# A change to a kernel

A Trainium2 kernel in Tile for eight cores. Each change is traced through the code before it is run; then its result is given, and at the end why.

## The inputs

From the reference program:

~~~python
D_MODEL = 1024
BATCH = 1
SEQ = 512
DEPTH = 1
GDN_H = 4
GDN_DK = 128
GDN_DV = 128
GDN_W = GDN_H * GDN_DV
CONV_W = 4
CHUNK = 64
SB_H = 4
SB_D = 128
SB_W = SB_H * SB_D
Q_BLOCK = 128
MEM_H = 4
MEM_D = 128
MEM_W = MEM_H * MEM_D
N_MEM = 256
N_BRANCH = 3
D_FF = 4 * D_MODEL
EPS = 1e-6
IN_SIZES = (3 * GDN_W, GDN_W, GDN_H, GDN_H, 3 * SB_W, MEM_W, N_BRANCH * D_MODEL)
D_IN = sum(IN_SIZES)
kernel_name = "hybrid_gdn_stickbreak_memxattn_gated_merge"
_drawn_inputs = setup_float32
def setup_float32(seed: int = 0) -> dict:
    key = jax.random.key(0)
    ks = jax.random.split(key, 24)
    f32 = jnp.float32
    nrm = lambda k, shape, scale: jax.random.normal(k, shape, f32) * scale
    gain = lambda k, n: 1.0 + 0.02 * jax.random.normal(k, (DEPTH, n), f32)
    dt = jnp.exp(jax.random.uniform(ks[5], (DEPTH, GDN_H), f32, np.log(1e-3), np.log(1e-1)))
    return {
        "x": nrm(ks[0], (BATCH, SEQ, D_MODEL), 1.0),
        "mem": nrm(ks[1], (BATCH, N_MEM, D_MODEL), 1.0),
        "norm1_g": gain(ks[2], D_MODEL),
        "w_in": nrm(ks[3], (DEPTH, D_MODEL, D_IN), D_MODEL ** -0.5),
        "conv_w": nrm(ks[4], (DEPTH, CONV_W, 3 * GDN_W), CONV_W ** -0.5),
        "a_log": jnp.log(jax.random.uniform(ks[6], (DEPTH, GDN_H), f32, 1.0, 16.0)),
        "dt_bias": jnp.log(jnp.expm1(dt)),
        "gdn_norm_g": gain(ks[7], GDN_DV),
        "sb_q_norm_g": gain(ks[8], SB_D),
        "sb_k_norm_g": gain(ks[9], SB_D),
        "mem_norm_g": gain(ks[10], D_MODEL),
        "w_mem_kv": nrm(ks[11], (DEPTH, D_MODEL, 2 * MEM_W), D_MODEL ** -0.5),
        "mem_q_norm_g": gain(ks[12], MEM_D),
        "mem_k_norm_g": gain(ks[13], MEM_D),
        "w_br_gdn": nrm(ks[14], (DEPTH, GDN_W, D_MODEL), GDN_W ** -0.5),
        "w_br_sb": nrm(ks[15], (DEPTH, SB_W, D_MODEL), SB_W ** -0.5),
        "w_br_mem": nrm(ks[16], (DEPTH, MEM_W, D_MODEL), MEM_W ** -0.5),
        "w_o": nrm(ks[17], (DEPTH, D_MODEL, D_MODEL), D_MODEL ** -0.5),
        "norm2_g": gain(ks[18], D_MODEL),
        "w_up": nrm(ks[19], (DEPTH, D_MODEL, D_FF), D_MODEL ** -0.5),
        "w_down": nrm(ks[20], (DEPTH, D_FF, D_MODEL), D_FF ** -0.5),
    }
def setup_float32(seed=0):
    import zlib
    import numpy as np
    out = dict(_drawn_inputs(seed))
    spreads = {}
    factors = {'norm1_g': 4.036,
     'gdn_norm_g': 21.83,
     'sb_q_norm_g': 32.046,
     'sb_k_norm_g': 27.096,
     'mem_norm_g': 8.0,
     'mem_q_norm_g': 8.0,
     'mem_k_norm_g': 8.0,
     'norm2_g': 12.304}
    for name, (base, spread) in spreads.items():
        noise = np.random.default_rng([zlib.crc32(name.encode()), seed]).standard_normal(out[name].shape)
        drawn = base * np.exp(spread * noise) if base else spread * noise
        out[name] = __import__('jax').numpy.asarray(drawn.astype(out[name].dtype))
    for name, factor in factors.items():
        out[name] = (out[name] * factor).astype(out[name].dtype)
    return out
def setup_inputs():
    return {k: jnp.asarray(v).astype(jnp.bfloat16) for k, v in setup_float32(0).items()}
~~~

## The kernel

This version passes the check below. Parts that the changes do not touch are left out, as marked.

~~~python
from contextlib import ExitStack
from concourse import mybir
import concourse.bass as bass
BF = mybir.dt.bfloat16
F32 = mybir.dt.float32
A = mybir.ActivationFunctionType
ALU = mybir.AluOpType
EPS = 1e-6
CORES = ("core_a", "core_b", "hbm")
GROUPS = [list(range(8))]
def input_shard_spec():
    col = (None, None, CORES)
    return {
        "w_br_gdn": col,
        "w_br_sb": col,
        "w_br_mem": col,
        "w_o": col,
        "w_up": col,
        "w_down": (None, CORES, None),
    }
def kernel(tc, ins, outs):
    nc = tc.nc
    V, S, G, T = nc.vector, nc.scalar, nc.gpsimd, nc.tensor
# ... lines 24 to 28 left out
    ds = bass.ds
    I = lambda r: getattr(r, "ins", r)
# ... lines 31 to 46 left out
    ):
        def sb(shape, dt, name, tag=None):
            return P.tile(shape, dt, name=name, tag=tag or name)
        def tmp(n, dt, name):
            kind = "b" if dt == BF else "f"
            size = 512 if n > 256 else 256
            t_ = W.tile([128, size], dt, name=name, tag=f"{kind}{size}")
            return t_[:, 0:n]
        def tmp4(dt, name):
            return tmp(512, dt, name).rearrange("p (c s) -> p c s", c=4)
        def acc():
            return PA.tile([128, 512], F32, name="acc", tag="acc")
        def aux():
            return PA.tile([128, 512], F32, name="aux", tag="aux")
        def auxb():
            return PA.tile([128, 512], BF, name="auxb", tag="aux")
        def gdn(i):
            return PB.tile([128, 512], F32, name=f"gdn{i}", tag=f"gdn{i}")
# ... lines 65 to 80 left out
        def wcol(base, name):
            t_ = sb([128, 8, 128], BF, name, tag={"wk": "t2c", "wv": "t2d", "wq": "t2e"}.get(name, name))
            nc.sync.dma_start(out=t_[:], in_=w_in[:, ds(base + h * 128, 128)].rearrange("(k p) c -> p k c", p=128))
            return t_
        onesf = sb([128, 128], F32, "onesf")
        V.memset(onesf[:], 1.0)
        warm = W.tile([128, 512], BF, name="warm", tag="b512")
# ... lines 88 to 98 left out
        def sel(out_, in_, pattern, op, base, cm):
            G.affine_select(out=out_, in_=in_, pattern=pattern, compare_op=op, fill=0.0, base=base, channel_multiplier=cm)
        ident = sb([128, 128], BF, "ident")
# ... lines 102 to 104 left out
        triub = sb([128, 128], BF, "triub")
# ... lines 106 to 111 left out
        for n, m in enumerate((1, 2, 4, 8, 16, 32, 64)):
# ... lines 113 to 118 left out
            else:
                t_ = W.tile([128, 64], BF, name=f"bdt{m}", tag="bdt", bufs=2)
# ... lines 121 to 125 left out
        def colvec(src, n, name):
            t_ = sb([128, n], BF, name)
            nc.sync.dma_start(out=t_[:], in_=src.rearrange("(k p) -> p k", p=128))
            return t_
        wskv = sb([128, 8, 2, 128], BF, "wskv")
        wqq = sb([128, 8, 2, 128], BF, "wqq")
        wmkv = sb([128, 8, 2, 128], BF, "wmkv")
        wg = sb([128, 8, 3, 128], BF, "wg")
        def wpart(dst, src, off):
            nc.sync.dma_start(out=dst, in_=src[:, ds(off, 128)].rearrange("(k p) c -> p k c", p=128))
# ... lines 136 to 145 left out
        wq = wcol(0, "wq")
        skg = colvec(ins["sb_k_norm_g"][0], 1, "skg")
        sqg = colvec(ins["sb_q_norm_g"][0], 1, "sqg")
        mqg = colvec(ins["mem_q_norm_g"][0], 1, "mqg")
        gng = colvec(ins["gdn_norm_g"][0], 1, "gng")
        n2g = sb([128, 1], BF, "n2g")
        nc.sync.dma_start(out=n2g[:], in_=ins["norm2_g"][0, ds(pid * 128, 128)].unsqueeze(1))
        mkg = colvec(ins["mem_k_norm_g"][0], 1, "mkg")
        wpart(wg[:, :, 2, :], w_in, 4104 + 2 * 1024 + pid * 128)
        wz = wcol(1536, "wz")
# ... lines 156 to 160 left out
        held = sb([1, 2], BF, "held")
        def hold_loads(i, t_, fn):
            gate_ = nc.sync.dma_start(out=held[:, i:i + 1], in_=t_[0:1, 0:1])
            with tc.issue_after(I(gate_)):
                fn()
        def mid_loads():
            for i in (1, 0):
                wpart(wg[:, :, i, :], w_in, 4104 + i * 1024 + pid * 128)
            nc.sync.dma_start(out=xo[:], in_=x[:, ds(pid * 128, 128)].rearrange("(t p) c -> p t c", p=128))
            for t_, nm in zip(wbr, ("w_br_gdn", "w_br_sb", "w_br_mem")):
                nc.sync.dma_start(out=t_[:], in_=ins[nm][0].rearrange("(k p) c -> p k c", p=128))
            nc.sync.dma_start(out=wo[:], in_=ins["w_o"][0].rearrange("(k p) c -> p k c", p=128))
        def end_loads():
            for i in range(4):
                nc.sync.dma_start(out=wup[:, 2 * i:2 * i + 2, :], in_=ins["w_up"][0][i * 256:(i + 1) * 256, :].rearrange("(k p) c -> p k c", p=128))
            for i in range(4):
                nc.sync.dma_start(out=wdn[:, i, :], in_=ins["w_down"][0][i * 128:(i + 1) * 128, :])
        sh = {n: sb(v_[0], v_[1], n) for n, v_ in shared_shapes.items() if v_}
        cc = ctx.enter_context(tc.collective(replica_groups=GROUPS, shared_outs=[t_[:] for t_ in sh.values()], sems=len(shared_shapes)))
        sh.update(skn=sh["x1a0"], svn=sh["x1a1"], mkvn=sh["mixa0"])
        AG = "R p f -> S p R f"
        def bcast(name, src, pat=AG, kind="repeat"):
            s_ = cc.sems[sid[name]]
            inc = cc.remote_dma_broadcast_einops(sh[name][:], src, remote_sem=s_, **{kind: pat})
            cc.wait_inc(s_, inc, acquire=[sh[name][:]])
        def rstd(dst, src, eps=None):
            S.activation(dst, src, A.Ln, bias=epst[:, 0:1])
            return S.activation(dst, dst, A.Exp, scale=-0.5)
        class Norm:
            def __init__(self, src, t, gb, dT, nm, both_v=False):
                self.src, self.t, self.gb, self.dT, self.nm, self.both_v = src, t, gb, dT, nm, both_v
            def load(self):
                t = self.t
                self.ssq = sb([128, 1], F32, f"{self.nm}ssq{t}")
                junk = W.tile([128, 1024], BF, name="junk", tag="junk", bufs=1)
                self.xg = W.tile([128, 1024], BF, name="xg", tag="xg", bufs=2)
                S.activation(junk[:], self.src[:, t, :], A.Square, scale=1.0 / 32, accum_out=self.ssq[:])
                V.tensor_mul(self.xg[:], self.src[:, t, :], self.gb[:])
                rstd(self.ssq[:], self.ssq[:])
                self.dg = sb([128, 128], BF, f"{self.nm}dg{t}")
                V.tensor_scalar(self.dg[:], ident[:], self.ssq[:], None, op0=ALU.mult)
            def trans(self, banks):
                self.ps = banks
                for hf in range(2):
                    for k in range(4):
                        kk_ = hf * 4 + k
                        T.matmul(self.ps[hf][:, k * 128:(k + 1) * 128], lhsT=self.xg[:, kk_ * 128:(kk_ + 1) * 128], rhs=self.dg[:], start=True, stop=True)
            def evac(self):
                t = self.t
                for hf in range(2):
                    o_ = self.dT[:, hf * 4:hf * 4 + 4, t * 128:(t + 1) * 128]
                    i_ = self.ps[hf][:].rearrange("p (k s) -> p k s", k=4)
                    if hf or self.both_v:
                        self.last_v = V.tensor_copy(o_, i_)
                    else:
                        self.last_s = S.copy(o_, i_)
        def proj(ps, w, rhs, n):
            for k in range(8):
                mm = T.matmul(ps, lhsT=w[:, k, :], rhs=rhs[:, k, :], start=(k == 0), stop=(k == 7))
            return mm
        hT = sb([128, 8, 512], BF, "hT")
# ... lines 222 to 225 left out
        def tile_proj(t):
            ts = slice(t * 128, (t + 1) * 128)
            for k in range(8):
                T.matmul(abv[:, t, :], lhsT=hT[:, k, ts], rhs=wab[:, k, :], start=(t == 0 and k == 0), stop=(t == 3 and k == 7), skip_group_check=True)
            for k in range(8):
                T.matmul(kps[:, ts], lhsT=wk[:, k, :], rhs=hT[:, k, ts], start=(t == 0 and k == 0), stop=(t == 3 and k == 7), skip_group_check=True)
        ET = mybir.EngineType
        with tc.manual_schedule(engines={ET.PE, ET.Activation, ET.DVE}):
# ... lines 234 to 248 left out
            tile_proj(3)
        def ownv(a):
            return a.rearrange("p (i two) -> p i two", two=2)[:, :, ds(par, 1)].squeeze(2)
        after_start = ExitStack()
        after_start.enter_context(tc.issue_after(I(xn[3].last_s)))
        after_start.enter_context(tc.issue_after(I(xn[3].last_v)))
        dw = sb([128, 3, 4, 128], BF, "dw", tag="t3")
        cwf = sb([128, 3, 4], F32, "cwf")
# ... lines 257 to 259 left out
        hTo = sb([128, 8, 256], BF, "hTo")
        G.tensor_copy(hTo[:].unsqueeze(3), hT[:].rearrange("p k (i two) -> p k i two", two=2)[:, :, :, ds(par, 1)])
        mn = Norm(mt, 0, mgb, sb([128, 8, 128], BF, "mT"), "m")
        mn.xg = W.tile([128, 1024], BF, name="xg", tag="xg", bufs=2)
# ... lines 264 to 271 left out
        hp = tc.high_priority
        last_tanh = []
        tbl = []
        def after_tanh(fn):
            if not tbl:
                with ExitStack() as es:
                    for lt in last_tanh:
                        es.enter_context(tc.issue_after(I(lt)))
                    tbl.append(S.preload_act_table_set("natural_log_exp_and_others"))
            with tc.issue_after(I(tbl[0])):
                return fn()
        def flat(a):
            return a[:].rearrange("p c s -> p (c s)")
        def bc(col):
            return col.unsqueeze(2).to_broadcast([128, 4, 128])
        def silu2(ps, n, name):
            th = tmp(n, BF, name + "th")
            with tc.issue_after(I(lnsp)):
                last_tanh.append(S.activation(th, ps, A.Tanh, scale=0.5))
            o = sb([128, n], BF, name + "o")
            V.scalar_tensor_tensor(o[:], th, 1.0, ps, op0=ALU.add, op1=ALU.mult)
            return o
        def silu2e(ps, n, name):
            sg = tmp(n, F32, name + "sg")
            S.activation(sg, ps, A.Exp, scale=-1.0)
            V.tensor_scalar(sg, sg, 1e30, None, op0=ALU.min)
            after_tanh(lambda: S.activation(sg, sg, A.Ln, bias=1.0))
            S.activation(sg, sg, A.Exp, scale=-1.0)
            o = sb([128, n], BF, name + "o")
            V.scalar_tensor_tensor(o[:], sg, 2.0, ps, op0=ALU.mult, op1=ALU.mult)
            return o
        def conv_pre(ps, name, own=False):
            pre = W.tile([128, 520], BF, name=name + "pre", tag="pre", bufs=2)
            V.memset(pre[:, 0:3], 0.0)
            S.copy(pre[:, ds(3 - par, 512)] if own else pre[:, 3:515], ps)
            return pre
        def conv_mm(cp, pre, i, j, own=False):
            if own:
                view = pre[:, 0:516].rearrange("p (i two) -> p i two", two=2)
                T.matmul(cp[:, 0:256], lhsT=dw[:, i, j, :], rhs=view[:, j // 2:j // 2 + 256, j % 2], start=(j == 0), stop=(j == 3))
            else:
                T.matmul(cp[:], lhsT=dw[:, i, j, :], rhs=pre[:, j:j + 512], start=(j == 0), stop=(j == 3))
        def rstd2(ap):
            with hp():
                G.tensor_scalar(ap, ap, EPS, None, op0=ALU.add)
                G.tensor_tensor(ap, ap, mhalf[:, 0:1].to_broadcast(list(ap.shape)), op=ALU.pow)
        def to_T(pt, blks, gain, name):
            n = len(blks)
            for i, b in enumerate(blks):
                T.transpose(pt[:, i * 128:(i + 1) * 128], b, ident[:])
            o = sb([128, n * 128], BF, name)
            S.activation(o[:], pt[:, 0:n * 128], A.Copy, scale=gain)
            return o
        R = {"ln": [], "late": [], "fin": False}
        def accb():
            return PA.tile([128, 512], BF, name="accb", tag="acc")
        def sumsq(blks, name):
            ssq = sb([128, len(blks)], F32, name)
            for n, b in enumerate(blks):
                jk = tmp(128, BF, "jk")
                S.activation(jk, b, A.Square, scale=128 ** -0.5, accum_out=ssq[:, n:n + 1])
            return ssq
        def gate(i, bank=None):
            gp = acc() if bank is None else gdn(bank)
            for k in range(8):
                T.matmul(gp[:], lhsT=wg[:, k, i, :], rhs=hT[:, k, :], start=(k == 0), stop=(k == 7))
                if k < 7:
                    yield
            gt = sb([128, 512], F32, f"gate{i}", tag=("wz", "mt", "wmkv")[i])
            gpv = gp[:].rearrange("p (i two) -> p two i", two=2)
            gtv = gt[:].rearrange("p (two i) -> p two i", two=2)
            def evac():
                with ExitStack() as es:
                    for l_ in R["ln"]:
                        es.enter_context(tc.issue_after(I(l_)))
                    S.activation(gtv, gpv, A.Tanh, scale=0.5)
                R[f"gate{i}"] = gt
            if R["fin"]:
                evac()
            else:
                R["late"].append(evac)
            yield
        pend = []
        def later(n, fn):
            pend.append([n, fn])
        def tick():
            due = [p_ for p_ in pend if p_[0] <= 0]
            pend[:] = [p_ for p_ in pend if p_[0] > 0]
            for p_ in pend:
                p_[0] -= 1
            for _, fn in due:
                fn()
        mixp = [None, None]
        def branch(n, i):
            for p in range(2):
                yp = aux()
                for hh in range(4):
                    R["last_mm"] = T.matmul(yp[:, 0:256], lhsT=wbr[i][:, hh, :], rhs=sh[f"rcv{i}"][:, 2 * hh + p, :], start=(hh == 0), stop=(hh == 3))
                    if hh == 1:
                        yield
                gy = sb([128, 256], F32, f"gy{i}{p}", tag="BM%d" % (1 << (2 * i + p)))
                gt = R[f"gate{i}"][:, p * 256:(p + 1) * 256]
                V.scalar_tensor_tensor(gy[:], gt, 1.0, yp[:, 0:256], op0=ALU.add, op1=ALU.mult)
                if n:
                    dst = sb([128, 256], F32, f"mx{i}{p}", tag=("BM64", "LW")[p]) if n == 1 else sb([128, 256], BF, f"mx{i}{p}")
                    V.tensor_add(dst[:], gy[:], mixp[p][:])
                    mixp[p] = dst
                else:
                    mixp[p] = gy
                if n == 2:
                    bcast(f"mixa{p}", mixp[p][:])
                yield
        def fillers():
            def silu_chain(ps, n, name, done, o4=4, o5=5, eng=V):
                sg = tmp(n, F32, name + "sg")
                o = sb([128, n], BF, name + "o")
                later(0, lambda: S.activation(sg, ps, A.Exp, scale=-1.0))
                later(1, lambda: eng.tensor_scalar(sg, sg, 1e30, None, op0=ALU.min))
                later(2, lambda: R["ln"].append(S.activation(sg, sg, A.Ln, bias=1.0)))
                later(3, lambda: S.activation(sg, sg, A.Exp, scale=-1.0))
                later(o4, lambda: V.scalar_tensor_tensor(o[:], sg, 2.0, ps, op0=ALU.mult, op1=ALU.mult))
                later(o5, lambda: done(o))
# ... lines 394 to 399 left out
            def m_sq():
                junk = W.tile([128, 1024], BF, name="junk", tag="junk", bufs=1)
                S.activation(junk[:], mt[:, 0, :], A.Square, scale=1.0 / 32, accum_out=mn.ssq[:])
# ... lines 403 to 415 left out
            sko = sb([128, 256], BF, "sko")
            mask_p(8)
            def send_k():
                V.tensor_mul(sko[:].rearrange("p (t c) -> p t c", t=2), kvv[:, :, 0, :], kss[:].unsqueeze(2).to_broadcast([128, 2, 128]))
                bcast("skn", sko[:])
                rstd2(mn.ssq[:])
                mn.dg = sb([128, 128], BF, "mdg")
                G.tensor_scalar(mn.dg[:], ident[:], mn.ssq[:], None, op0=ALU.mult)
                G.tensor_tensor(rb[:], sse[:], mhalf[:, 0:1].to_broadcast([128, 4]), op=ALU.pow)
                mask_p(16)
                bcast("svn", svo[:])
                hold_loads(0, sko, mid_loads)
            later(5, send_k)
            yield
            cp = acc()
            for j in range(4):
                conv_mm(cp, vpre, 2, j)
                if j < 3:
                    yield
            silu_chain(cp[:], 512, "v", lambda o: R.__setitem__("vs", o), 6, 6)
            later(4, lambda: (V.tensor_mul(beg[:], pcol[:], egc), V.tensor_mul(kv_[:, :, 0, :], kp, bc(beg[:]))))
            later(8, lambda: V.tensor_mul(kde[:], kp, bc(eg2)))
            yield
            qqp = aux()
            for t in range(2):
                for k in range(8):
                    T.matmul(qqp[:, t * 256:(t + 1) * 256], lhsT=hTo[:, k, t * 128:(t + 1) * 128], rhs=wqq[:, k].rearrange("p i c -> p (i c)"), start=(k == 0), stop=(k == 7))
                    if k % 2 and not (t and k == 7):
                        yield
            qqv = qqp[:].rearrange("p (b c) -> p b c", c=128)
            qq = sb([128, 4, 128], BF, "qq")
            qss_ = sb([128, 4], F32, "qqss")
            def qq_sq(bs):
                for b in bs:
                    jk = tmp(128, BF, "jk")
                    S.activation(jk, qqv[:, b, :], A.Square, scale=128 ** -0.5, accum_out=qss_[:, b:b + 1])
            def qq_pow():
                qq_sq(range(4))
                rstd2(qss_[:])
                mask_p(32)
                mask_p(64)
            def qq_mul():
                V.tensor_mul(qq[:], qqv, qss_[:].unsqueeze(2).to_broadcast([128, 4, 128]))
                for j in range(4):
                    G.tensor_scalar(dw[:, 0, j, :], ident[:], cwf[:, 0, j:j + 1], None, op0=ALU.mult)
                R["eA"] = sb([128, 4, 128], BF, "eA")
                G.tensor_mul(R["eA"][:], E[:], triub[:].unsqueeze(1).to_broadcast([128, 4, 128]))
                R["qq"] = qq
            later(0, qq_pow)
            later(4, qq_mul)
            yield
            pt = accb()
            vs = R["vs"]
            for c in range(4):
                T.transpose(pt[:, c * 128:(c + 1) * 128], vs[:, c * 128:(c + 1) * 128], ident[:])
            pv_ = pt[:].rearrange("p (c s) -> p c s", c=4)
            def kv_v():
                V.scalar_tensor_tensor(rb[:], rb[:], 0.5, beta[:], op0=ALU.mult, op1=ALU.mult)
                V.tensor_mul(kv_[:, :, 1, :], pv_, bc(rb[:]))
            later(1, kv_v)
            yield
            mT = mn.dT
            bk = []
            for hf in range(2):
                pt = acc()
                bk.append(pt)
                for k in range(4):
                    kk_ = hf * 4 + k
                    T.matmul(pt[:, k * 128:(k + 1) * 128], lhsT=mn.xg[:, kk_ * 128:(kk_ + 1) * 128], rhs=mn.dg[:], start=True, stop=True)
                if not hf:
                    S.copy(mT[:, 0:4, :], bk[0][:].rearrange("p (k s) -> p k s", k=4))
                yield
            later(1, lambda: V.tensor_copy(mT[:, 4:8, :], bk[1][:].rearrange("p (k s) -> p k s", k=4)))
            gsc = sb([128, 2], F32, "gsc")
            gkf = sb([128, 2], F32, "gkf")
            qps = acc()
            for k in range(4):
                T.matmul(qps[:], lhsT=wq[:, k, :], rhs=hT[:, k, :], start=(k == 0), stop=False)
                if k == 1:
                    V.tensor_scalar(gsc[:, 0:1], sqg[:], 128 ** -0.5, None, op0=ALU.mult)
                    V.tensor_scalar(gsc[:, 1:2], mqg[:], 128 ** -0.5, None, op0=ALU.mult)
                    V.tensor_copy(gkf[:, 0:1], skg[:])
                    V.tensor_copy(gkf[:, 1:2], mkg[:])
                yield
            skr = lambda t: sh["skn"][:, ds(2 * h + t // 2, 1), (t % 2) * 128:(t % 2) * 128 + 128].squeeze(1)
            svr = lambda t: sh["svn"][:, ds(2 * h + t // 2, 1), (t % 2) * 128:(t % 2) * 128 + 128].squeeze(1)
            mkr = lambda t, i: sh["mkvn"][:, ds(2 * h + t, 1), i * 128:(i + 1) * 128].squeeze(1)
            qq = R["qq"]
            sqT = to_T(auxb(), [qq[:, 0, :], qq[:, 2, :]], gsc[:, 0:1], "sqT")
            yield
            skT = to_T(auxb(), [skr(t) for t in range(4)], gkf[:, 0:1], "skT")
            yield
            mkp = acc()
            for k in range(4):
                T.matmul(mkp[:, 0:256], lhsT=mT[:, k, :], rhs=wmkv[:, k].rearrange("p i c -> p (i c)"), start=(k == 0), stop=False)
                if k == 1:
                    yield
# ... lines 513 to 519 left out
            def mk_sq():
                jk = tmp(128, BF, "jk")
                S.activation(jk, mkp[:, 0:128], A.Square, scale=128 ** -0.5, accum_out=mss[:])
                S.copy(mko[:, 128:256], mkp[:, 128:256])
                rstd2(mss[:])
            def mk_send():
                V.tensor_scalar(mko[:, 0:128], mkp[:, 0:128], mss[:], None, op0=ALU.mult)
                bcast("mkvn", mko[:])
                hold_loads(1, mko, end_loads)
            later(0, mk_sq)
            later(2, mk_send)
            yield
            offs = [(0, 0, 256), (0, 256, 192), (1, 0, 128), (1, 128, 64)]
            fo_ = [0, 256, 448, 576]
            aw = sb([128, 640], F32, "aw")
# ... lines 535 to 539 left out
            def sb_step(b, step):
                _, f0, n = halves[b]
                z, fs = zps[b][:, 0:n], slice(f0, f0 + n)
                if step == 0:
                    S.activation(ew[:, fs], z, A.Abs)
                elif step == 1:
                    S.activation(ew[:, fs], ew[:, fs], A.Exp, scale=-1.0)
                elif step == 2:
                    R["ln"].append(S.activation(ew[:, fs], ew[:, fs], A.Ln, bias=1.0))
                elif step == 3:
                    V.scalar_tensor_tensor(aw[:, fs], z, 0.0, ew[:, fs], op0=ALU.min, op1=ALU.subtract)
                elif step == 4:
                    V.tensor_sub(Lw[:, fs], aw[:, fs], z)
                    for t in (0, 1) if b == 0 else (2, 3):
                        G.tensor_mul(Lw[:, fo_[t]:fo_[t] + 64], Lw[:, fo_[t]:fo_[t] + 64], mo[:])
                    R[f"Lw{b}"] = Lw
            for t, (b, o, n) in enumerate(offs):
                T.matmul(zps[b][:, o:o + n], lhsT=skT[:, t * 128:(t + 1) * 128], rhs=sqT[:, 64 * t:256], start=True, stop=True)
                if t == 1:
                    for k in range(5):
                        later(k, lambda k=k: sb_step(0, k))
                    yield
            for k in range(5):
                later(k + 1, lambda k=k: sb_step(1, k))
            yield
            for k in range(4, 8):
                T.matmul(qps[:], lhsT=wq[:, k, :], rhs=hT[:, k, :], start=False, stop=(k == 7))
                if k < 7:
                    yield
            qpre = conv_pre(qps[:], "q", own=True)
            yield
            qmT = to_T(accb(), [qq[:, 1, :], qq[:, 3, :]], gsc[:, 1:2], "qmT")
            yield
            kmT = to_T(accb(), [mkr(t, 0) for t in range(2)], gkf[:, 1:2], "kmT")
            yield
            scp = acc()
            for t in range(2):
                T.matmul(scp[:, t * 256:(t + 1) * 256], lhsT=qmT[:, t * 128:(t + 1) * 128], rhs=kmT[:], start=True, stop=True)
# ... lines 578 to 580 left out
            def sm0():
                V.tensor_reduce(out=nmx[:], in_=scp[:].rearrange("p (t m) -> p t m", t=2), axis=mybir.AxisListType.X, op=ALU.max)
                V.tensor_scalar(nmx[:], nmx[:], -1.0, None, op0=ALU.mult)
            def sm1(t):
                S.activation(pe[:, t, :], scp[:, t * 256:(t + 1) * 256], A.Exp, bias=nmx[:, t:t + 1], accum_out=dn[:, t:t + 1])
            def sm2():
                V.reciprocal(dn[:], dn[:])
                for t in range(2):
                    V.tensor_scalar(pe[:, t, :], pe[:, t, :], dn[:, t:t + 1], None, op0=ALU.mult)
                R["pe"] = pe
            later(0, sm0)
            later(1, lambda: sm1(0))
            later(2, lambda: sm1(1))
            later(3, sm2)
            yield
            cp2 = gdn(0)
            for j in range(4):
                conv_mm(cp2, qpre, 0, j, own=True)
                if j == 1:
                    yield
            def q_done(o):
                R["qs"] = o
                R["qd"] = sb([128, 256], BF, "qd")
                V.tensor_mul(R["qd"][:], o[:], egB[:])
                R["qss"] = sb([128, 256], BF, "qss")
                S.activation(R["qss"][:], o[:], A.Square, scale=(128 * EPS) ** 0.5)
            silu_chain(cp2[:, 0:256], 256, "q", q_done)
            yield
            zp = acc()
            for k in range(8):
                T.matmul(zp[:, 0:256], lhsT=wz[:, k, :], rhs=hTo[:, k, :], start=(k == 0), stop=(k == 7))
                if k % 2 and k < 7:
                    yield
            gnh = sb([128, 1], F32, "gnh")
            G.tensor_scalar(gnh[:], gng[:], 0.5, None, op0=ALU.mult)
            def z_done(o):
                R["zgg"] = sb([128, 256], F32, "zgg")
                G.tensor_scalar(R["zgg"][:], o[:], gnh[:], None, op0=ALU.mult)
            silu_chain(zp[:, 0:256], 256, "z", z_done)
            yield
            bps = [aux(), aux()]
            Lw0, Lw1 = R["Lw0"], R["Lw1"]
            for t, (b, o, n) in enumerate(offs):
                T.matmul(bps[b][:, o:o + n], lhsT=tril[:], rhs=Lw[:, fo_[t]:fo_[t] + n], start=(t in (0, 2)), stop=False, skip_group_check=True)
            yield
            for t, (b, o, n) in enumerate(offs):
# ... lines 627 to 630 left out
            def att_step(b, step):
                _, f0, n = halves[b]
                fs = slice(f0, f0 + n)
                if step == 0:
                    V.tensor_add(aw[:, fs], aw[:, fs], bps[b][:, 0:n])
                else:
                    S.activation(att[:, fs], aw[:, fs], A.Exp)
                    for t in (0, 1) if b == 0 else (2, 3):
                        G.tensor_mul(att[:, fo_[t]:fo_[t] + 64], att[:, fo_[t]:fo_[t] + 64], mo[:])
                    R[f"att{b}"] = att
            later(0, lambda: att_step(0, 0))
            later(1, lambda: (att_step(0, 1), att_step(1, 0)))
            later(2, lambda: att_step(1, 1))
            yield
            g1 = gate(1)
            pp = accb()[:].rearrange("p (m q) -> p m q", m=2)
            pe = R["pe"]
            for t in range(2):
                for m in range(2):
                    T.transpose(pp[:, m, t * 128:(t + 1) * 128], pe[:, t, m * 128:(m + 1) * 128], ident[:])
            peT = sb([128, 2, 256], BF, "peT")
            V.tensor_copy(peT[:], pp)
            yield
            extra(2)
            kq = gdn(1)
            qs = R["qs"]
            for c in range(4):
                T.matmul(kq[:, c * 64:(c + 1) * 64], lhsT=ks[:, c * 128:(c + 1) * 128], rhs=qs[:, c * 64:(c + 1) * 64], start=True, stop=True)
            R["AT"] = sb([128, 256], BF, "AT")
            V.tensor_mul(R["AT"][:], kq[:, 0:256], ownv(flat(R["eA"])))
            yield
            next(g1)
            yield
            mop = aux()
            for m in range(2):
                T.matmul(mop[:, 0:256], lhsT=mkr(m, 1), rhs=peT[:, m, :], start=(m == 0), stop=(m == 1))
            sendm = sb([128, 256], BF, "sendm")
            V.tensor_copy(sendm[:], mop[:, 0:256])
# ... lines 669 to 672 left out
            for t in range(4):
                n = 256 - 64 * t
                T.matmul(sop[:, 64 * t:256], lhsT=svr(t), rhs=att[:, fo_[t]:fo_[t] + n], start=(t == 0), stop=(t == 3), skip_group_check=True)
            sends = sb([128, 256], BF, "sends")
            V.tensor_copy(sends[:], sop[:, 0:256])
            bcast("rcv1", sends[:])
            yield
            for _ in g1:
                yield
            xop = auxb()
            for t in range(4):
                T.transpose(xop[:, t * 128:(t + 1) * 128], xo[:, t, :], ident[:])
            xoT = sb([128, 512], F32, "xoT", tag="t2c")
            V.tensor_copy(xoT[:].rearrange("p (two i) -> p two i", two=2), xop[:].rearrange("p (i two) -> p two i", two=2))
            n2f = sb([128, 1], F32, "n2f")
            V.tensor_copy(n2f[:], n2g[:])
            R["xoT"], R["n2f"] = xoT, n2f
            yield
            for _ in range(2):
                next(spare, None)
                yield
            yield from branch(0, 1)
            for _ in spare:
                yield
            yield from branch(1, 2)
            yield from branch(2, 0)
        stream = fillers()
        def spare_units():
            yield from gate(2, 2)
            yield from gate(0, 0)
        spare = spare_units()
        def extra(n):
            for _ in range(n):
                next(spare, None)
        def fill(n):
            for _ in range(n):
                if next(stream, "end") == "end":
                    while pend:
                        tick()
                    return
                tick()
# ... lines 714 to 733 left out
            beta = sb([128, 4], F32, "beta")
            last_tanh.append(S.activation(beta[:], bcol[:], A.Tanh, scale=0.5))
        fill(5)
        with hp():
# ... lines 738 to 744 left out
            GB = gdn(3)
# ... lines 746 to 755 left out
            E = sb([128, 4, 128], BF, "E")
            R["e"] = S.activation(E[:], dD, A.Exp, scale=-1.0)
            tbl.append(S.preload_act_table_set("natural_log_exp_and_others"))
        kv_ = sb([128, 4, 2, 128], BF, "kv_", tag="t2d")
        rb = sb([128, 4], F32, "rb")
        fill(3)
        with hp():
# ... lines 763 to 774 left out
            LW = sb([128, 4, 128], BF, "LW")
            BM = {m: sb([128, 4, 128], BF, f"BM{m}") for m in (1, 2, 4, 8, 16, 32, 64)}
            def mask(m, s):
                cs = slice(2 * s, 2 * s + 2)
                return V.tensor_mul(BM[m][:, cs, :], LW[:, cs, :], lm[m].unsqueeze(1).to_broadcast([128, 2, 128]))
            for c in range(4):
                V.scalar_tensor_tensor(LW[:, c, :], kk[:, c * 128:(c + 1) * 128], pcol[:, c:c + 1], E[:, c, :], op0=ALU.mult, op1=ALU.mult)
                if c % 2:
                    mask(1, c // 2)
            def mask_p(m):
                return G.tensor_mul(BM[m][:], LW[:], lm[m].unsqueeze(1).to_broadcast([128, 4, 128]))
            mask_p(4)
        egB = sb([128, 256], BF, "egB")
# ... lines 788 to 797 left out
        TT, TM = [None, None], [None, None]
        ib = ident[:].unsqueeze(1).to_broadcast([128, 2, 128])
        Wn = [None, None]
        def inv_y(m, s):
            with hp():
                pY = gdn(2 if m == 1 and s else 0)
                if m == 1:
                    for c in range(2):
                        T.matmul(pY[:, c * 128:(c + 1) * 128], lhsT=BM[1][:, 2 * s + c, :], rhs=ident[:], start=True, stop=True)
                    TT[s] = W.tile([128, 2, 128], BF, name="TT", tag=f"TT{s}", bufs=2)
                    TM[s] = W.tile([128, 2, 128], BF, name="TM", tag=f"TM{s}", bufs=2)
# ... lines 809 to 819 left out
                Wn[s] = W.tile([128, 2, 128], BF, name="Wn", tag=f"Wn{s}", bufs=2)
# ... lines 821 to 824 left out
        def inv_x(m, s):
            with hp():
                nTT = W.tile([128, 2, 128], BF, name="TT", tag=f"TT{s}", bufs=2)
                nTM = W.tile([128, 2, 128], BF, name="TM", tag=f"TM{s}", bufs=2) if m < 64 else None
# ... lines 829 to 839 left out
            def copy_tm():
                if m < 64:
                    S.copy(flat(nTM), pX[:, 256:512])
            return copy_tm
        steps = [(inv_y, 1)] + [(f_, m) for m in (2, 4, 8, 16, 32, 64) for f_ in (inv_y, inv_x)]
        for k in range(len(steps)):
# ... lines 846 to 850 left out
            elif k > 1:
                f_, m = steps[k - 1]
                late_ops.append(f_(m, 1))
            for fn in late_ops:
                if fn:
                    fn()
            extra(2 if k == 5 else 0)
            fill((2, 2, 4, 3, 3)[k] if k < 5 else 2)
            extra(2 if k == 12 else 0)
        def TTc(c):
            return TT[c // 2][:, c % 2, :]
        uw = sb([128, 4, 2, 128], BF, "uw", tag="t2e")
        nw = sb([128, 4, 128], BF, "nw")
        inv_x(64, 1)
        for s in range(2):
            with hp():
                p_ = gdn(1 + 2 * s)
                for c in range(2):
# ... lines 869 to 874 left out
                if s:
                    V.tensor_copy(o_, p_[:])
                    S.mul(on, pn[:, 0:256], -1.0)
                else:
                    S.copy(o_, p_[:])
                    V.tensor_scalar(on, pn[:, 0:256], -1.0, None, op0=ALU.mult)
            if not s:
                extra(1)
                fill(1)
        fill(2)
        nPT = sb([128, 2, 128], BF, "nPT")
        with hp():
            p_ = gdn(1)
            for c in range(2):
                T.matmul(p_[:, c * 128:(c + 1) * 128], lhsT=uw[:, c + 1, 0, :], rhs=kde[:, c + 1, :], start=True, stop=True)
# ... lines 890 to 893 left out
        for c in range(4):
            with hp():
# ... lines 896 to 909 left out
                if c:
                    pv = gdn(1)
                    T.matmul(pv[:, 0:128], lhsT=TTc(c), rhs=kv_[:, c, 1, :], start=True, stop=False)
                    T.matmul(pv[:, 0:128], lhsT=nw[:, c, :], rhs=st_bf[c][:], start=False, stop=True)
                    v_ = sb([128, 128], BF, f"vn{c}")
                    S.copy(v_[:], pv[:, 0:128])
                    vn.append(v_[:])
            fill(3)
            extra((0, 1, 0, 0)[c])
        fill(3)
        sendg = sb([128, 256], BF, "sendg")
        qd, qss, AT, zgg = R["qd"], R["qss"], R["AT"], R["zgg"]
        def fin_gdn(chunks, bank):
            lo, n = chunks[0] * 64, len(chunks) * 64
            with hp():
                oT = gdn(bank)
                for i, c in enumerate(chunks):
                    cs, o_ = slice(c * 64, (c + 1) * 64), oT[:, i * 64:(i + 1) * 64]
# ... lines 928 to 946 left out
                fill(2)
        bcast("rcv0", sendg[:])
        R["fin"] = True
        for fn in reversed(R["late"]):
            fn()
        fill(1000)
        pe_order.__exit__(None, None, None)
# ... lines 954 to 959 left out
        def keep_warm(after, n):
            with tc.issue_after(I(after)):
                wp = aux()
                for _ in range(n):
                    T.matmul(wp[:], lhsT=wo[:, 0, :], rhs=wup[:, 0, :], start=True, stop=True)
# ... lines 965 to 985 left out
        def bank():
            nb[0] += 1
            return banks[nb[0] % 5]()
# ... lines 989 to 1006 left out
        V.tensor_reduce(out=rs2[:], in_=sh["sqa"][:].rearrange("p r t -> p t r"), axis=mybir.AxisListType.X, op=ALU.add)
# ... lines 1008 to 1025 left out
        def reduce(t):
            fp = aux()
            for r in range(8):
                T.matmul(fp[:, 0:128], lhsT=ident[:], rhs=sh[f"prt{t}"][:, r, :], start=(r == 0), stop=(r == 7))
            fo = sb([128, 128], BF, f"fo{t}")
            V.tensor_add(fo[:], fp[:, 0:128], x1t[:, t * 128:(t + 1) * 128])
            bcast(f"fin{t}", fo[:])
            nc.sync.dma_start(out=outv[t // 2, (t % 2) * 128:(t % 2) * 128 + 128, :], in_=sh[f"fin{t}"][:].rearrange("p r f -> p (r f)"))
# ... lines 1034 to 1047 left out
~~~

## The check

Each version is built for the chip and then run in the instruction-level simulator with its race detector on. The run must end, and the outputs must be finite and agree with the reference within bounds. A version can fail by a data race, a semaphore race, a deadlock, NaN or inf, wrong values, a read of memory that it has not written, or a refusal by the build. The simulator fills memory that was never written with NaN and refuses most reads of bytes that still belong to an earlier tile. Tile gives a tile its slot at its first write; tiles of one tag take their slots in the order in which the code first writes them, while other ready work may be reordered; a deadlock over slots is found when the kernel is built.

## Change 1, to the kernel above

~~~diff
--- before.py
+++ after.py
@@ -436,43 +436,41 @@
             later(4, lambda: (V.tensor_mul(beg[:], pcol[:], egc), V.tensor_mul(kv_[:, :, 0, :], kp, bc(beg[:]))))
             later(8, lambda: V.tensor_mul(kde[:], kp, bc(eg2)))
             yield
-            qqp = aux()
-            for t in range(2):
-                for k in range(8):
-                    T.matmul(qqp[:, t * 256:(t + 1) * 256], lhsT=hTo[:, k, t * 128:(t + 1) * 128], rhs=wqq[:, k].rearrange("p i c -> p (i c)"), start=(k == 0), stop=(k == 7))
-                    if k % 2 and not (t and k == 7):
-                        yield
-            qqv = qqp[:].rearrange("p (b c) -> p b c", c=128)
-            qq = sb([128, 4, 128], BF, "qq")
-            qss_ = sb([128, 4], F32, "qqss")
-            def qq_sq(bs):
-                for b in bs:
-                    jk = tmp(128, BF, "jk")
-                    S.activation(jk, qqv[:, b, :], A.Square, scale=128 ** -0.5, accum_out=qss_[:, b:b + 1])
-            def qq_pow():
-                qq_sq(range(4))
-                rstd2(qss_[:])
-                mask_p(32)
-                mask_p(64)
-            def qq_mul():
-                V.tensor_mul(qq[:], qqv, qss_[:].unsqueeze(2).to_broadcast([128, 4, 128]))
+            def dw_q():
                 for j in range(4):
-                    G.tensor_scalar(dw[:, 0, j, :], ident[:], cwf[:, 0, j:j + 1], None, op0=ALU.mult)
-                R["eA"] = sb([128, 4, 128], BF, "eA")
-                G.tensor_mul(R["eA"][:], E[:], triub[:].unsqueeze(1).to_broadcast([128, 4, 128]))
-                R["qq"] = qq
-            later(0, qq_pow)
-            later(4, qq_mul)
-            yield
-            pt = accb()
-            vs = R["vs"]
-            for c in range(4):
-                T.transpose(pt[:, c * 128:(c + 1) * 128], vs[:, c * 128:(c + 1) * 128], ident[:])
-            pv_ = pt[:].rearrange("p (c s) -> p c s", c=4)
-            def kv_v():
-                V.scalar_tensor_tensor(rb[:], rb[:], 0.5, beta[:], op0=ALU.mult, op1=ALU.mult)
-                V.tensor_mul(kv_[:, :, 1, :], pv_, bc(rb[:]))
-            later(1, kv_v)
+                    S.activation(dw[:, 0, j, :], ident[:], A.Copy, scale=cwf[:, 0, j:j + 1])
+            later(3, dw_q)
+            gsc = sb([128, 2], F32, "gsc")
+            gkf = sb([128, 2], F32, "gkf")
+            qps = acc()
+            for k in range(8):
+                T.matmul(qps[:], lhsT=wq[:, k, :], rhs=hT[:, k, :], start=(k == 0), stop=(k == 7))
+                if k == 1:
+                    V.tensor_scalar(gsc[:, 0:1], sqg[:], 128 ** -0.5, None, op0=ALU.mult)
+                    V.tensor_scalar(gsc[:, 1:2], mqg[:], 128 ** -0.5, None, op0=ALU.mult)
+                    V.tensor_copy(gkf[:, 0:1], skg[:])
+                    V.tensor_copy(gkf[:, 1:2], mkg[:])
+                if k < 7:
+                    yield
+            qpre = conv_pre(qps[:], "q", own=True)
+            yield
+            cp2 = gdn(2)
+            for j in range(4):
+                conv_mm(cp2, qpre, 0, j, own=True)
+                if j == 1:
+                    yield
+            def q_done(o):
+                R["qs"] = o
+            def q_more():
+                o = R["qs"]
+                R["qd"] = sb([128, 256], BF, "qd")
+                G.tensor_mul(R["qd"][:], o[:], egB[:])
+                R["qss"] = sb([128, 256], BF, "qss")
+                with hp():
+                    G.tensor_scalar(R["qss"][:], o[:], 128 * EPS, None, op0=ALU.mult)
+                    G.tensor_mul(R["qss"][:], R["qss"][:], o[:])
+            R["q_more"] = q_more
+            silu_chain(cp2[:, 0:256], 256, "q", q_done)
             yield
             mT = mn.dT
             bk = []
@@ -486,25 +484,13 @@
                     S.copy(mT[:, 0:4, :], bk[0][:].rearrange("p (k s) -> p k s", k=4))
                 yield
             later(1, lambda: V.tensor_copy(mT[:, 4:8, :], bk[1][:].rearrange("p (k s) -> p k s", k=4)))
-            gsc = sb([128, 2], F32, "gsc")
-            gkf = sb([128, 2], F32, "gkf")
-            qps = acc()
-            for k in range(4):
-                T.matmul(qps[:], lhsT=wq[:, k, :], rhs=hT[:, k, :], start=(k == 0), stop=False)
-                if k == 1:
-                    V.tensor_scalar(gsc[:, 0:1], sqg[:], 128 ** -0.5, None, op0=ALU.mult)
-                    V.tensor_scalar(gsc[:, 1:2], mqg[:], 128 ** -0.5, None, op0=ALU.mult)
-                    V.tensor_copy(gkf[:, 0:1], skg[:])
-                    V.tensor_copy(gkf[:, 1:2], mkg[:])
-                yield
-            skr = lambda t: sh["skn"][:, ds(2 * h + t // 2, 1), (t % 2) * 128:(t % 2) * 128 + 128].squeeze(1)
-            svr = lambda t: sh["svn"][:, ds(2 * h + t // 2, 1), (t % 2) * 128:(t % 2) * 128 + 128].squeeze(1)
-            mkr = lambda t, i: sh["mkvn"][:, ds(2 * h + t, 1), i * 128:(i + 1) * 128].squeeze(1)
-            qq = R["qq"]
-            sqT = to_T(auxb(), [qq[:, 0, :], qq[:, 2, :]], gsc[:, 0:1], "sqT")
-            yield
-            skT = to_T(auxb(), [skr(t) for t in range(4)], gkf[:, 0:1], "skT")
-            yield
+            qqp = aux()
+            def qq_half(t):
+                for k in range(8):
+                    T.matmul(qqp[:, t * 256:(t + 1) * 256], lhsT=hTo[:, k, t * 128:(t + 1) * 128], rhs=wqq[:, k].rearrange("p i c -> p (i c)"), start=(k == 0), stop=(k == 7))
+                    if k % 2 and not (t and k == 7):
+                        yield
+            yield from qq_half(0)
             mkp = acc()
             for k in range(4):
                 T.matmul(mkp[:, 0:256], lhsT=mT[:, k, :], rhs=wmkv[:, k].rearrange("p i c -> p (i c)"), start=(k == 0), stop=False)
@@ -528,6 +514,65 @@
                 hold_loads(1, mko, end_loads)
             later(0, mk_sq)
             later(2, mk_send)
+            yield
+            yield from qq_half(1)
+            qqv = qqp[:].rearrange("p (b c) -> p b c", c=128)
+            qq = sb([128, 4, 128], BF, "qq")
+            qss_ = sb([128, 4], F32, "qqss")
+            def qq_sq(bs):
+                for b in bs:
+                    jk = tmp(128, BF, "jk")
+                    S.activation(jk, qqv[:, b, :], A.Square, scale=128 ** -0.5, accum_out=qss_[:, b:b + 1])
+            def qq_pow():
+                qq_sq(range(4))
+                rstd2(qss_[:])
+                mask_p(32)
+                R["eA"] = sb([128, 4, 128], BF, "eA")
+                G.tensor_mul(R["eA"][:], E[:], triub[:].unsqueeze(1).to_broadcast([128, 4, 128]))
+                mask_p(64)
+                R["q_more"]()
+            def qq_mul():
+                V.tensor_mul(qq[:], qqv, qss_[:].unsqueeze(2).to_broadcast([128, 4, 128]))
+                R["qq"] = qq
+            later(0, qq_pow)
+            later(4, qq_mul)
+            yield
+            pt = accb()
+            vs = R["vs"]
+            for c in range(4):
+                T.transpose(pt[:, c * 128:(c + 1) * 128], vs[:, c * 128:(c + 1) * 128], ident[:])
+            pv_ = pt[:].rearrange("p (c s) -> p c s", c=4)
+            def kv_v():
+                V.scalar_tensor_tensor(rb[:], rb[:], 0.5, beta[:], op0=ALU.mult, op1=ALU.mult)
+                V.tensor_mul(kv_[:, :, 1, :], pv_, bc(rb[:]))
+            later(1, kv_v)
+            yield
+            zp = acc()
+            for k in range(8):
+                T.matmul(zp[:, 0:256], lhsT=wz[:, k, :], rhs=hTo[:, k, :], start=(k == 0), stop=(k == 7))
+                if k % 2 and k < 7:
+                    yield
+            gnh = sb([128, 1], F32, "gnh")
+            G.tensor_scalar(gnh[:], gng[:], 0.5, None, op0=ALU.mult)
+            def z_done(o):
+                R["zgg"] = sb([128, 256], F32, "zgg")
+                V.tensor_scalar(R["zgg"][:], o[:], gnh[:], None, op0=ALU.mult)
+            silu_chain(zp[:, 0:256], 256, "z", z_done)
+            yield
+            qq = R["qq"]
+            skr = lambda t: sh["skn"][:, ds(2 * h + t // 2, 1), (t % 2) * 128:(t % 2) * 128 + 128].squeeze(1)
+            svr = lambda t: sh["svn"][:, ds(2 * h + t // 2, 1), (t % 2) * 128:(t % 2) * 128 + 128].squeeze(1)
+            mkr = lambda t, i: sh["mkvn"][:, ds(2 * h + t, 1), i * 128:(i + 1) * 128].squeeze(1)
+            sqT = to_T(auxb(), [qq[:, 0, :], qq[:, 2, :]], gsc[:, 0:1], "sqT")
+            yield
+            skT = to_T(auxb(), [skr(t) for t in range(4)], gkf[:, 0:1], "skT")
+            yield
+            kq = gdn(2)
+            qs = R["qs"]
+            for c in range(4):
+                T.matmul(kq[:, c * 64:(c + 1) * 64], lhsT=ks[:, c * 128:(c + 1) * 128], rhs=qs[:, c * 64:(c + 1) * 64], start=True, stop=True)
+            R["AT"] = sb([128, 256], BF, "AT")
+            V.tensor_mul(R["AT"][:], kq[:, 0:256], ownv(flat(R["eA"])))
             yield
             offs = [(0, 0, 256), (0, 256, 192), (1, 0, 128), (1, 128, 64)]
             fo_ = [0, 256, 448, 576]
@@ -562,12 +607,6 @@
             for k in range(5):
                 later(k + 1, lambda k=k: sb_step(1, k))
             yield
-            for k in range(4, 8):
-                T.matmul(qps[:], lhsT=wq[:, k, :], rhs=hT[:, k, :], start=False, stop=(k == 7))
-                if k < 7:
-                    yield
-            qpre = conv_pre(qps[:], "q", own=True)
-            yield
             qmT = to_T(accb(), [qq[:, 1, :], qq[:, 3, :]], gsc[:, 1:2], "qmT")
             yield
             kmT = to_T(accb(), [mkr(t, 0) for t in range(2)], gkf[:, 1:2], "kmT")
@@ -593,31 +632,9 @@
             later(2, lambda: sm1(1))
             later(3, sm2)
             yield
-            cp2 = gdn(0)
-            for j in range(4):
-                conv_mm(cp2, qpre, 0, j, own=True)
-                if j == 1:
-                    yield
-            def q_done(o):
-                R["qs"] = o
-                R["qd"] = sb([128, 256], BF, "qd")
-                V.tensor_mul(R["qd"][:], o[:], egB[:])
-                R["qss"] = sb([128, 256], BF, "qss")
-                S.activation(R["qss"][:], o[:], A.Square, scale=(128 * EPS) ** 0.5)
-            silu_chain(cp2[:, 0:256], 256, "q", q_done)
-            yield
-            zp = acc()
-            for k in range(8):
-                T.matmul(zp[:, 0:256], lhsT=wz[:, k, :], rhs=hTo[:, k, :], start=(k == 0), stop=(k == 7))
-                if k % 2 and k < 7:
-                    yield
-            gnh = sb([128, 1], F32, "gnh")
-            G.tensor_scalar(gnh[:], gng[:], 0.5, None, op0=ALU.mult)
-            def z_done(o):
-                R["zgg"] = sb([128, 256], F32, "zgg")
-                G.tensor_scalar(R["zgg"][:], o[:], gnh[:], None, op0=ALU.mult)
-            silu_chain(zp[:, 0:256], 256, "z", z_done)
-            yield
+            for _ in range(3):
+                next(spare, None)
+                yield
             bps = [aux(), aux()]
             Lw0, Lw1 = R["Lw0"], R["Lw1"]
             for t, (b, o, n) in enumerate(offs):
@@ -642,7 +659,6 @@
             later(1, lambda: (att_step(0, 1), att_step(1, 0)))
             later(2, lambda: att_step(1, 1))
             yield
-            g1 = gate(1)
             pp = accb()[:].rearrange("p (m q) -> p m q", m=2)
             pe = R["pe"]
             for t in range(2):
@@ -650,16 +666,6 @@
                     T.transpose(pp[:, m, t * 128:(t + 1) * 128], pe[:, t, m * 128:(m + 1) * 128], ident[:])
             peT = sb([128, 2, 256], BF, "peT")
             V.tensor_copy(peT[:], pp)
-            yield
-            extra(2)
-            kq = gdn(1)
-            qs = R["qs"]
-            for c in range(4):
-                T.matmul(kq[:, c * 64:(c + 1) * 64], lhsT=ks[:, c * 128:(c + 1) * 128], rhs=qs[:, c * 64:(c + 1) * 64], start=True, stop=True)
-            R["AT"] = sb([128, 256], BF, "AT")
-            V.tensor_mul(R["AT"][:], kq[:, 0:256], ownv(flat(R["eA"])))
-            yield
-            next(g1)
             yield
             mop = aux()
             for m in range(2):
@@ -677,7 +683,9 @@
             V.tensor_copy(sends[:], sop[:, 0:256])
             bcast("rcv1", sends[:])
             yield
-            for _ in g1:
+            for _ in spare:
+                yield
+            for _ in gate(0):
                 yield
             xop = auxb()
             for t in range(4):
@@ -688,18 +696,14 @@
             V.tensor_copy(n2f[:], n2g[:])
             R["xoT"], R["n2f"] = xoT, n2f
             yield
-            for _ in range(2):
-                next(spare, None)
-                yield
+            yield
             yield from branch(0, 1)
-            for _ in spare:
-                yield
             yield from branch(1, 2)
             yield from branch(2, 0)
         stream = fillers()
         def spare_units():
+            yield from gate(1, 0)
             yield from gate(2, 2)
-            yield from gate(0, 0)
         spare = spare_units()
         def extra(n):
             for _ in range(n):
@@ -854,9 +858,7 @@
             for fn in late_ops:
                 if fn:
                     fn()
-            extra(2 if k == 5 else 0)
             fill((2, 2, 4, 3, 3)[k] if k < 5 else 2)
-            extra(2 if k == 12 else 0)
         def TTc(c):
             return TT[c // 2][:, c % 2, :]
         uw = sb([128, 4, 2, 128], BF, "uw", tag="t2e")
@@ -879,9 +881,9 @@
                     S.copy(o_, p_[:])
                     V.tensor_scalar(on, pn[:, 0:256], -1.0, None, op0=ALU.mult)
             if not s:
-                extra(1)
                 fill(1)
         fill(2)
+        extra(2)
         nPT = sb([128, 2, 128], BF, "nPT")
         with hp():
             p_ = gdn(1)
@@ -915,7 +917,7 @@
                     S.copy(v_[:], pv[:, 0:128])
                     vn.append(v_[:])
             fill(3)
-            extra((0, 1, 0, 0)[c])
+            extra(2)
         fill(3)
         sendg = sb([128, 256], BF, "sendg")
         qd, qss, AT, zgg = R["qd"], R["qss"], R["AT"], R["zgg"]
@@ -947,7 +949,7 @@
                 fill(2)
         bcast("rcv0", sendg[:])
         R["fin"] = True
-        for fn in reversed(R["late"]):
+        for fn in R["late"]:
             fn()
         fill(1000)
         pe_order.__exit__(None, None, None)
~~~

### Trace

1. The hunks, in order.
- The fillers after the v convolution: the `qqp` block and the `vs` transposes move down. `dw_q` (ScalarE), `qps` (acc), `qpre`, and `cp2` (now `gdn(2)`) move up, and `q_more` is new on GpSimd.
- `qqp` (aux) is split into `qq_half(0)` and `qq_half(1)` around `mkp`. The second half is followed by `qq_pow` (with `mask_p(32)`, `eA`, `mask_p(64)`, `q_more`), the `vs` transposes, `zp`, `sqT`/`skT`, and `kq` in `gdn(2)`.
- The later q, z, `g1` and `kq` blocks go. Three `next(spare)` calls come in.
- The spare gates are now `gate(1, 0)` and `gate(2, 2)`, and `gate(0)` takes acc.
- The `extra` calls move, and `R["late"]` runs forwards.

2. `dw_q`: `S.activation(dw[:, 0, j, :], ident[:], A.Copy, scale=cwf[...])`. A [128,1] scale pointer is legal on ScalarE. Call u the filler unit that ends with the yield after `later(5, send_k)`. The v convolution takes units u+1 to u+4, so `later(3)` fires in tick u+7. `conv_mm(cp2, ...)` starts in unit u+13, so the diagonals are traced before their readers.

3. `q_more` reads `R["qs"]`. `silu_chain` is registered in unit u+14, and `done` fires in tick u+19. `q_more` runs from `qq_pow`, whose unit is at least u+26. The operands of `G.tensor_mul` and `G.tensor_scalar` (`o`, `egB`, `qss`) are SBUF tiles, which GpSimd may touch. The arithmetic is o·128·EPS·o, which equals the old Square with scale (128·EPS)^0.5.

4. Is `R["qq"]` set before it is read? Let U be the `qq_pow` unit; `later(4, qq_mul)` fires in tick U+4. The `vs` transposes are U+1, `zp` is U+2 to U+5, and `qq = R["qq"]` runs in U+6. It is set. `qqp` holds one aux bank until then, and no other printed aux request falls between.

5. Do the two halves of `qqp` damage each other? By the Trainium skill's PSUM page, `first_mm` clears bits over the whole bank and leaves the data. Half 0 has stopped accumulating when half 1 starts, so nothing is lost. `mkp` lies in another tile.

6. Bank 2: the printed `inv_y` line takes `gdn(2 ...)` only for m == 1 and s == 1, which is likely called at k = 1 (the dispatch lines are left out). `cp2`, in unit u+13, comes later. `kq` is in unit u+34+x, where x counts yields in the unprinted `mkp` lines. Gate 2 is spare unit 9. The `extra` calls alone give 2+2+2+2 before it, so it is reached at c = 3. In the old code `R["AT"]` came in unit u+42+x and had to exist after the same fills; the new one comes eight units earlier. This order holds.

7. Bank 0: `gate(1, 0)` keeps `gdn(0)` until the `R["late"]` evacuation. It starts at the `extra(2)` after the `uw` loop, past the last `inv_y`. Whether `fin_gdn` or the chunk lines use `gdn(0)` is left out. The late order itself only runs ready evacuations, and `gate(0)` is drained before `branch(0, 1)`.

8. Moved writes with readers outside the fillers: `mask_p(32)` and `mask_p(64)` are the only printed writers of `BM[32]` and `BM[64]`. Are they still traced before the inversion levels of those names?
 Unit count of `qq_pow`: v gives 4, `qps` 8 (u+12), `cp2` 2 (u+14), `mT` 2 (u+16), `qq_half(0)` 4 (u+20), `mkp` 2+x (u+22+x), and `qq_half(1)` 3 plus the closing yield. It fires in tick u+26+x. In the old order it was u+12: 4, then 7 yields, then 1.

9. A lower bound for u. The generator calls `mask_p(8)` directly, and `def mask_p` executes only after `fill(5)` and `fill(3)`, that is after 8 units. A call before then would meet an unbound name, so that unit is 9 or later and u ≥ 9. The old tick was thus at least 21, and the new one is at least 35+x.

10. Fills before the reader. `steps` is y1, y2, x2, y4, x4, y8, x8, y16, x16, y32, x32, y64, x64. Level 32 of `inv_y` for s = 0 is k = 9. Filled by then: 8, plus 2+2+4+3+3 = 14 (22 after k = 4), plus 2 each for k = 5, 6, 7, 8, giving 30. Level 64 is k = 11, with 34 filled.
 The old tick 21 lies before 30. The new tick 35+x lies after both 30 and 34. The diff leaves the `fill((2, 2, 4, 3, 3)[k] ...)` budget unchanged, so nothing in it makes up the 14+x extra units.

11. Can unseen lines close this? Fills before `mask_p` is defined raise u by the same amount. Only the few lines after `egB` could add any, and five or more would be needed. The body of `inv_y` is partly left out; its printed part reads `BM[1]` at level 1, and the dictionary is keyed by the same m values.

12. What follows if the order is as counted? At k = 9 TensorE gets a matmul with `BM[32]` as operand, with no write to that tile yet traced. A later GpSimd write cannot be a dependency of an earlier-traced read; it becomes a write after the read. The tile's bytes are unwritten at the read, or belong to no live slot.

13. Weighing. The q path, bank 2, aux and the gates close on the printed counts; `gdn(0)` in `fin_gdn` is open. The earliest and strongest fault is the late `mask_p(32)`: tick 35 or more against a reader at 30 filled units, for every schedule, since trace order fixes it. The forecast is a read of never-written mask tiles, with the unseen fills after `egB` as the remaining doubt.

Verdict before the run: it reads memory that it has not written, or goes out of bounds (chance of passing: 36 in 100).

### Result

The version read memory that it had not written, or went out of bounds.

~~~text
concourse.bass_interp.WorkerFailure: Worker process crashed during simulation: 3 (exit code 1)
Worker 3 raised RuntimeError: Attempt to read data for sbuf tensor BM32_516 (id: 118) accessed memory that's uninitialized
~~~

## Trying a fix

Steps 8 to 12 found it: Worker 3's `BM32_516` (id 118) is `BM[32]`, read after 30 printed fills but written from tick 35. Both masks return ahead of the inversion. `kv_v` slipped likewise, to tick 37 or later against 38 fills before `uw`; its block moves ahead of `cp2`.

~~~diff
--- before.py
+++ after.py
@@ -441,4 +441,5 @@
                     S.activation(dw[:, 0, j, :], ident[:], A.Copy, scale=cwf[:, 0, j:j + 1])
             later(3, dw_q)
+            later(4, lambda: (mask_p(32), mask_p(64)))
             gsc = sb([128, 2], F32, "gsc")
             gkf = sb([128, 2], F32, "gkf")
@@ -454,4 +455,14 @@
                     yield
             qpre = conv_pre(qps[:], "q", own=True)
+            yield
+            pt = accb()
+            vs = R["vs"]
+            for c in range(4):
+                T.transpose(pt[:, c * 128:(c + 1) * 128], vs[:, c * 128:(c + 1) * 128], ident[:])
+            pv_ = pt[:].rearrange("p (c s) -> p c s", c=4)
+            def kv_v():
+                V.scalar_tensor_tensor(rb[:], rb[:], 0.5, beta[:], op0=ALU.mult, op1=ALU.mult)
+                V.tensor_mul(kv_[:, :, 1, :], pv_, bc(rb[:]))
+            later(1, kv_v)
             yield
             cp2 = gdn(2)
@@ -527,8 +538,6 @@
                 qq_sq(range(4))
                 rstd2(qss_[:])
-                mask_p(32)
                 R["eA"] = sb([128, 4, 128], BF, "eA")
                 G.tensor_mul(R["eA"][:], E[:], triub[:].unsqueeze(1).to_broadcast([128, 4, 128]))
-                mask_p(64)
                 R["q_more"]()
             def qq_mul():
@@ -537,14 +546,4 @@
             later(0, qq_pow)
             later(4, qq_mul)
-            yield
-            pt = accb()
-            vs = R["vs"]
-            for c in range(4):
-                T.transpose(pt[:, c * 128:(c + 1) * 128], vs[:, c * 128:(c + 1) * 128], ident[:])
-            pv_ = pt[:].rearrange("p (c s) -> p c s", c=4)
-            def kv_v():
-                V.scalar_tensor_tensor(rb[:], rb[:], 0.5, beta[:], op0=ALU.mult, op1=ALU.mult)
-                V.tensor_mul(kv_[:, :, 1, :], pv_, bc(rb[:]))
-            later(1, kv_v)
             yield
             zp = acc()
~~~

The masks fire in tick u+9, after `LW` and `mask_p(16)` and before the old u+12. The transposes return to unit u+13, after `vs` exists at u+10, and `kv_v` fires at u+14. `cp2` moves one unit, `zp` and `kq` keep theirs, and `qq_mul` still precedes `qq = R["qq"]`. The order of the acc tiles changes, which could bring a slot deadlock, and left-out users of `gdn(2)` or another late write remain possible. Passing is more likely than not. Chance of passing: 72 in 100.

The patched version passed the check.

The pass shows that the mask order now holds; each hunk was not tested alone, and nothing was run on a chip. The early masks cure the fault and give up their late place on GpSimd. "Both masks return ahead of the inversion" says too much: the inversion starts at k = 0, and at the lower bound of u, with only the printed fills, tick u+9 is tick 18 and falls in the fill of k = 3. The masks come ahead of levels 32 and 64, which begin after 30 and 34 printed fills. The `kv_v` move is not proven needed: "to tick 37 or later against 38 fills before `uw`" shows no slip, since 37 precedes 38. Its reader there is left out and guessed; the first printed one, `pv`, comes after at least 44 fills.

## Why change 1 failed

Of its own, Tile makes an instruction in straight code depend only on a write traced before it; the message, a read of an uninitialized `BM32` tile, fits this. In the passing kernel `qq_pow` fired in tick u+12, ahead of inversion levels 32 and 64, and nothing but that place protected the two masks. The reading instruction is left out of the print, likely in `inv_y`. A chip (not run) would be harmed too, because the inversion would use whatever bytes lay there.

The trace in hindsight. The forecast was right. Steps 8 to 10 decided it, and their counts (u+12, u+26+x, 30, 34) recount correctly on the printed lines.

Step 2 is false: "`later(3)` fires in tick u+7". It is registered in unit u+5, after the yield that ends u+4, so it fires in tick u+8, still before unit u+13.

Step 6 leaves a gap: "so it is reached at c = 3" omits the three filler calls `next(spare, None)` in units u+40+x to u+42+x. With u = 9 and x = 0 and only the printed fills, gate 2 starts at c = 2.

"called at k = 1" should read k = 0; it and the reader in steps 10 and 12 rest on left-out dispatch and `inv_y` lines.

Step 8 looks for moved writes with readers outside the fillers but names only the masks. `kv_v` is another: it moves from tick u+14 to u+28+x. The printed counts put it before its first printed reader at the lower bound of u, but leave the left-out `uw` lines open.

Step 10 writes "The old tick 21 lies before 30", but 21 is only the lower bound of that tick. Step 11 says too much with "Only the few lines after `egB` could add any": the left-out lines 846 to 850, inside the loop over `steps`, could hold a fill as well. The result settles the doubt over both places: no hidden fills saved level 32. The patched version keeps the gate banks, and its pass clears step 7's `gdn(0)` doubt.

To carry over. When blocks move within a generator driven by `fill` and `later`, recount the tick of every side write they carry, such as a mask, against the units filled before its reader outside the generator.
